# A change to a kernel

A Trainium2 kernel in raw Bass. Each change is traced through the code before it is run; then its result is given, and at the end why.

## The inputs

From the reference program:

~~~python
D_MODEL = 1024
BATCH = 1
SEQ = 512
DEPTH = 1
HEAD_DIM = 64
A_HEADS = 6
A_BRANCHES = ((128, 1), (512, 4), (2048, 16))
B_HEADS = 4
B_KEY_DIM = 32
B_VAL_DIM = 64
B_GATE_RANK = 16
B_GATE_TAU = 16.0
B_CHUNK = 16
C_HEADS = 6
C_BLOCK = 256
C_TOPK = 3
C_QCHUNK = 16
REL_BUCKETS = 32
REL_MAX_DIST = 2048
D_FF = 4 * D_MODEL
EPS = 1e-6
NEG_INF = -1e30
A_WIDTH = A_HEADS * HEAD_DIM
B_QK = B_HEADS * B_KEY_DIM
B_WIDTH = B_HEADS * B_VAL_DIM
C_WIDTH = C_HEADS * HEAD_DIM
MIX_WIDTH = A_WIDTH + B_WIDTH + C_WIDTH
IN_SIZES = (A_WIDTH, A_WIDTH, A_WIDTH, B_QK, B_QK, B_WIDTH, B_WIDTH, B_GATE_RANK, C_WIDTH, C_WIDTH, C_WIDTH)
IN_WIDTH = sum(IN_SIZES)
D_RNN = 1280
RNN_BLOCK = 64
N_RNN_BLOCKS = D_RNN // RNN_BLOCK
CONV_WIDTH = 4
LRU_C = 8.0
N_HEADS_MLA = 16
QK_NOPE = 64
QK_ROPE = 32
V_HEAD = 64
Q_LORA = 384
KV_LORA = 256
ROPE_THETA = 10000.0
Q_BLOCK = 128
D_FF_2 = 2816
FFN_CONV = 3
D_IN = D_RNN + Q_LORA + KV_LORA + QK_ROPE + 2 * D_MODEL
def setup_inputs(seed=0):
    out = dict(first_inputs(seed))
    for name, value in second_inputs(seed + 1).items():
        if name != "x":
            out[name + "_2"] = value
    return out
def setup_inputs(seed=0):
    import zlib
    import numpy as np
    out = dict(_drawn_inputs(seed))
    spreads = {}
    factors = {'norm1_w': 3.622,
     'gla_b_a': 4.137,
     'gla_norm_w': 8.0,
     'norm2_w': 3.366,
     'final_norm_w': 2.829,
     'b_ada_2': 3.409,
     'norm1_g_2': 8.0,
     'conv_b_2': 7.486,
     'b_gate_a_2': 64.0,
     'b_gate_x_2': 64.0,
     'q_norm_g_2': 8.0,
     'w_uq_2': 3.319,
     'kv_norm_g_2': 8.0,
     'norm2_g_2': 8.0,
     'ffn_conv_b_2': 33.593,
     'final_g_2': 7.708}
    for name, (base, spread) in spreads.items():
        noise = np.random.default_rng([zlib.crc32(name.encode()), seed]).standard_normal(out[name].shape)
        drawn = base * np.exp(spread * noise) if base else spread * noise
        out[name] = __import__('jax').numpy.asarray(drawn.astype(out[name].dtype))
    for name, factor in factors.items():
        out[name] = (out[name] * factor).astype(out[name].dtype)
    return out
~~~

## The kernel

This version passes the check below. Parts that the changes do not touch are left out, as marked.

~~~python
import math
from contextlib import ExitStack
import numpy as np
import concourse.bass as bass
from concourse import mybir
F32 = mybir.dt.float32
F32R = mybir.dt.float32r
I32 = mybir.dt.int32
ACT = mybir.ActivationFunctionType
ALU = mybir.AluOpType
AX_X = mybir.AxisListType.X
ds = bass.ds
# ... lines 13 to 15 left out
KT = D_MODEL // P
# ... lines 17 to 38 left out
D_RNN, RNN_BLOCK, CONV_W, LRU_C = 1280, 64, 4, 8.0
RT = D_RNN // P
# ... lines 41 to 103 left out
def repeat(eng, n, body):
    if n == 1:
        body(0)
    elif n > 1:
# ... lines 108 to 114 left out
        self.eng, self.sem, self.before, self.k, self.at, self.inside = eng, sem, 0, 0, 0, False
# ... lines 116 to 121 left out
        self.before, self.k, self.at, self.inside = self.before + self.per * rounds, 0, 0, False
# ... lines 123 to 131 left out
        self.n0, self.b0, self.nb, self.ks = Phase.slots, Phase.blocks, nb, ks
# ... lines 133 to 138 left out
def hybrid_stack(nc, io, out):
    Phase.slots = Phase.blocks = 0
    ctx = ExitStack()
    with ctx:
        sems = {}
        def S(name):
            if name not in sems:
                sems[name] = ctx.enter_context(nc.semaphore(name))
            return sems[name]
# ... lines 148 to 170 left out
        nsp = keep("nsp", [P, 3, RT])
# ... lines 172 to 174 left out
        R = top[0]
# ... lines 176 to 204 left out
        tailH, tailL, rest = R + size([P, RT, SEQ]), R + size(UH.shape) + size([P, RT, SEQ]), R + 2 * size(UH.shape)
# ... lines 206 to 209 left out
        xc, rA, rTh = region([("xc", [P, RT, SEQ], F32), ("rA", [P, 2, SEQ], F32), ("rTh", [P, 2, SEQ], F32)], rest)
# ... lines 211 to 216 left out
        ps = ctx.enter_context(nc.psum_tensor("ps", [P, 8, SEQ], F32))
# ... lines 218 to 225 left out
        gX = Phase(RT)
        gGate = Phase(2 * KT, counted=False)
# ... lines 228 to 244 left out
        for ph, dmas in ([(gB, 1), (gQK, 1), (gV, 1), (gOut, 3)] + [(g, 1) for pair in gFF for g in pair]
                         + [(gX, 1), (gGate, 1), (gLat, 1), (gRope, 3), (gPR, 1), (gHead, 4), (gPM, 1), (gOut2, 1),
# ... lines 247 to 251 left out
        def landed(ph, j, i=0, per=2):
            slot = ph.slot(j)
            k = len([x for x in range(j + 1) if ph.slot(x) == slot])
            return s_raw[slot], i * (16 * loads[ph] * (per // 2)) + (slot_base[ph][slot] + 16 * loads[ph] * k)
# ... lines 256 to 270 left out
        def _(sp):
# ... lines 272 to 292 left out
            for g, names in enumerate(VEC_GROUPS):
                r = 0
                for name, n in names:
                    if name.startswith("ffn_conv_w"):
                        src = io["ffn_conv_w_2"][int(name[-1])]
                    elif name == "conv_w_2":
# ... lines 299 to 411 left out
            stream(gX, 2, RT // 2, cols(w_in2, KT, lambda i, j: 2 * P * i + P * j))
# ... lines 413 to 416 left out
            stream(gGate, 2, 1, cols(w_in2, KT, lambda i, j: COL_GATE + P * j))
            pairs = RT // 2
            def gate_round(i):
                for j in range(2):
                    slot = gGate.slot(j)
                    load(2 * i + (gGate.n0 + 2 + j), slot,
# ... lines 423 to 426 left out
            stream(gGate, 2, KT - pairs, cols(w_in2, KT, lambda i, j: 2 * P * i + (COL_GATE + 2 * P * pairs + P * j)),
                   first=2 * pairs)
            sp.wait_ge(S("rnn_low"), RT)
# ... lines 430 to 461 left out
        def _(pool):
# ... lines 463 to 546 left out
            lows(gX, 2, RT // 2 - 1, first=2)
            lows(gGate, 2, KT)
# ... lines 549 to 565 left out
        def _(act):
            own = Steps(act, S("scalar_steps"))
            A = nc.scalar.activation
            def high(ph, j, n, loaded, kts=KT):
                act.wait_ge(*loaded)
                if not isinstance(n, int) or n >= 2:
                    act.wait_ge(s_mm, n - 1)
                slot = ph.slot(j)
                A(WH[slot][:, 0:kts, :], Wraw[slot][:, 0:kts, :], ACT.Copy).then_inc(s_hi, 1)
            def highs(ph, per, rounds, first=0):
                def body(i):
                    for j in range(per):
                        high(ph, first + j, per * i + (ph.n0 + first + j), landed(ph, first + j, i, per),
                             ph.ks[(first + j) % len(ph.ks)])
                repeat(act, rounds, body)
            def ff_high(ph, j, o, p, at=0):
                per = FF_SLOTS
                sem, v = landed(ph, j)
                high(ph, j, 2 * FF_SLOTS * o + 2 * p + (ph.n0 + j), (sem, 16 * per * o + 16 * p + v))
# ... lines 585 to 635 left out
            def qk_round(i):
                for j in range(4):
                    high(gQK, 2 + j, 4 * i + (gQK.n0 + 2 + j), landed(gQK, 2 + j, i, 4))
# ... lines 639 to 641 left out
            for j in range(4):
                if j < 2:
                    high(gQK, 2 + j, 4 * last + gQK.n0 + 2 + j, landed(gQK, 2 + j, last, 4))
                else:
                    high(gV, j - 2, gV.n0 + j - 2, landed(gV, j - 2))
# ... lines 647 to 651 left out
            for v in range(PAIRS):
                if v + 2 < PAIRS:
                    high(gV, v + 2, gV.n0 + v + 2, landed(gV, v + 2))
# ... lines 655 to 691 left out
            a_step(1, 1)
            def pair(p):
                a_step(2 * p + 2, 0)
                a_step(2 * p + 3, 1, p)
            repeat(act, PAIRS - 1, pair)
            for i in range(TB):
                a_turned(2 * PAIRS - 1, 1, i)
            pair_high("a", PAIRS - 1, actH)
            def out_squares(name, ph, next_high):
                def body(i, last=False):
                    for j in range(2):
                        if last:
                            next_high(j)
                        else:
                            high(ph, 2 + j, 2 * i + (ph.n0 + 2 + j), landed(ph, 2 + j, i))
                        square(name, 2 * i + j, j, (s_ev, 2 * i + (ph.b0 + j + 1)))
                peeled(act, KT // 2 - 1, body)
                body(KT // 2 - 1, True)
            out_squares("n2", gOut, lambda j: ff_high(gFF[0][0], j, 0, 0))
            norm_highs("n2", KT, lambda k: actH[:, k, :])
            A(cact[:], vec[:, VEC["c_2"]:VEC["c_2"] + KT], ACT.Silu).then_inc(S("c_ready"), 1)
            own.done(A(nsp[:, 1, :], vec[:, VEC["lru_param_2"]:VEC["lru_param_2"] + RT], ACT.Abs))
            A(nsp[:, 1, :], nsp[:, 1, :], ACT.Exp, scale=-1.0).then_inc(S("lru_exp"), 1)
            def relu(ph, o, gi, p, j):
                b = 2 * FF_SLOTS * o + 2 * p + (ph.b0 + j)
                f = 2 * KT * o + 2 * p + (KT * gi + j)
                act.wait_ge(s_mm, 2 * FF_SLOTS * o + 2 * p + (ph.n0 + j + 1))
                if not isinstance(f, int) or f >= 2:
                    act.wait_ge(S("hid_squared"), f - 1)
                A(T[j][:], ps[:, ph.bank(j), :], ACT.Relu).then_inc(s_ev_act, 1)
            def square_high(o, gi, p, j):
                f = 2 * KT * o + 2 * p + (KT * gi + j)
                act.wait_ge(S("hid_squared"), f + 1)
                A(UH[:, ds(2 * p + (KT * gi + j), 1), :].rearrange("p a t -> p (a t)"), T[2 + j][:], ACT.Copy
                  ).then_inc(S("hid_high"), 1)
            s_ev_act = S("hid_relu")
            def ff_group(o):
                for gi in range(2):
                    one, two = gFF[gi]
                    nxt = gFF[gi + 1][0] if gi == 0 else None
                    def first(p, one=one, gi=gi):
                        for j in range(2):
                            ff_high(one, j, o, p + 1)
                            relu(one, o, gi, p, j)
                        for j in range(2):
                            square_high(o, gi, p, j)
                    (repeat if o or gi else peeled)(act, KT // 2 - 1, first)
                    for j in range(2):
                        ff_high(two, j, o, 0)
                        relu(one, o, gi, KT // 2 - 1, j)
                    for j in range(2):
                        square_high(o, gi, KT // 2 - 1, j)
                    last = o == FF_GROUPS // 2 - 1 and gi == 1
                    def second(p, two=two, last=last):
                        for j in range(2):
                            ff_high(two, j, o, p + 1)
                            if last:
                                final_squares(p, j)
                    (peeled if last else repeat)(act, KT // 2 - 1, second)
                    if gi == 0:
                        for j in range(2):
                            ff_high(nxt, j, o, 0)
            def final_squares(p, j):
                there = (S("x_added"), 2 * p + (KT * (FF_GROUPS - 1) + j + 1))
                square("n3", 2 * p + j, j, there)
                square("n4", 2 * p + j, j, there, 2, 4, "final_norm_w")
            ff_group(0)
            for j in range(2):
                ff_high(gFF[0][0], j, 1, 0)
            ff_group(1)
            for j in range(2):
                high(gX, j, gX.n0 + j, landed(gX, j))
                final_squares(KT // 2 - 1, j)
            act.wait_ge(S("mod_ready"), 1)
            norm_highs("n4", KT, lambda k: actH[:, k, :], lambda k: mod[:, k:k + 1])
            def bias_at(name, t, j):
                return vec[:, ds(t + (VEC[name] + j), 1)]
            def rnn_sigmoids(t, j):
                act.wait_ge(S("rnn_gated"), t + (j + 1))
                if not isinstance(t, int) or t > 0:
# ... lines 772 to 778 stand in the diff
                    A(rA[:, j, :], T[j][:], ACT.Exp).then_inc(S("rnn_a"), 1)
                    A(rTh[:, j, :], T[j][:], ACT.Tanh, scale=-1.0).then_inc(S("rnn_tanh"), 1)
# ... lines 781 to 786 stand in the diff
            highs(gX, 2, RT // 2 - 1, first=2)
            highs(gGate, 2, 1)
# ... lines 789 to 795 stand in the diff
                        act.wait_ge(s_mm, 2 * i + (gGate.n0 + j + 1))
                        A(dst[:, ds(2 * i + (j - t0), 1), :].rearrange("p a t -> p (a t)"), ps[:, gGate.bank(j), :],
                          ACT.Sigmoid).then_inc(S("gate_evacuated"), 1)
# ... lines 799 to 805 stand in the diff
                gate_round(gM, KT, rnn=True)(i)
            for i in range(RT // 2, KT):
                gate_round(gM, KT, ahead=i + 1 < KT)(i)
            act.wait_ge(S("rot_angle"), 1)
            A(CS[NOPE:P, :], rott[NOPE:P, :], ACT.Sin).then_inc(S("rot_ready"), 1)
            for b in range(2, QT + KVT):
                high(gLat, b, gLat.n0 + b, landed(gLat, b))
            high(gRope, 0, gRope.n0, landed(gRope, 0))
            act.wait_ge(s_ev, gLat.b0 + QT)
            squares("nq", QT, lambda k: lat[:, k, :])
            def pr_high(n):
                high(gPR, n, gPR.n0 + n, landed(gPR, n), RNN_KS[n % 2])
            pr_high(0)
            root("nq", QT, Q_LORA)
            act.wait_ge(s_ev, gLat.b0 + QT + KVT)
            squares("nkv", KVT, lambda k: lat[:, QT + k, :])
            pr_high(1)
# ... lines 823 to 830 stand in the diff
            repeat(act, KT // 2 - 1, pr_round)
            def head_high(s, par):
                sem, v = landed(gHead, par)
                p = (s - par) // 2 if isinstance(s, int) else None
                high(gHead, par, s + gHead.n0, (sem, 64 * p + v) if p is not None else (sem, (s - par) * 32 + v),
                     QT + KVT)
            def key_evac(s, par):
                act.wait_ge(S("m_kv_made"), s + 1)
                A(Kp[0:NOPE, par, :], ps[0:NOPE, 1, :], ACT.Copy).then_inc(S("m_k_ready"), 1)
            def value_evac(s, par):
                act.wait_ge(S("m_v_turned"), s + 1)
                if not isinstance(s, int) or s >= 2:
                    act.wait_ge(S("m_weighted"), s - 1)
                A(Vp[:, par, :, :], ps[:, 1, 0:TB * VH].rearrange("p (t d) -> p t d", d=VH), ACT.Copy
                  ).then_inc(S("m_v_ready"), 1)
            head_high(0, 0)
            head_high(1, 1)
            key_evac(0, 0)
            value_evac(0, 0)
            def head(s, par, more, ahead, p=None):
                for i in range(TB):
                    exps("m", LP2, s, par, i)
                    if not (isinstance(s, int) and s == 0):
                        turned("m", PT2, s - 1, i)
                    if i == 0 and p is not None:
                        pair_high("m", p, UH)
                if more:
                    key_evac(s + 1, 1 - par)
                if ahead:
                    head_high(s + 2, par)
                if more:
                    value_evac(s + 1, 1 - par)
            head(0, 0, True, True)
            def head_pair(p, before=None):
                head(2 * p + 1, 1, True, True, before)
                head(2 * p + 2, 0, True, True)
            head_pair(0)
            repeat(act, N_MLA // 2 - 3, lambda p: head_pair(p + 1, p))
            head(N_MLA - 3, 1, True, True, N_MLA // 2 - 3)
            head(N_MLA - 2, 0, True, False)
            head(N_MLA - 1, 1, False, False, N_MLA // 2 - 2)
            for i in range(TB):
                turned("m", PT2, N_MLA - 1, i)
            highs(gPM, 2, 1)
            pair_high("m", N_MLA // 2 - 1, UH)
            def merged_high(p, j):
                act.wait_ge(S("merged"), 2 * p + (j + 1))
                A(actH[:, ds(2 * p + j, 1), :].rearrange("p a t -> p (a t)"), T[j][:], ACT.Copy).then_inc(S("merged_high"), 1)
            def pm_round(p):
                for j in range(2):
                    sem, v = landed(gPM, 2 + j)
                    high(gPM, j, 2 * p + (gPM.n0 + 2 + j), (sem, 16 * p + v))
                for j in range(2):
                    merged_high(p, j)
            repeat(act, KT // 2 - 1, pm_round)
            highs(gOut2, 2, 1)
            for j in range(2):
                merged_high(KT // 2 - 1, j)
            out_squares("n5", gOut2, lambda j: high(gUp, j, gUp.n0 + j, landed(gUp, j)))
            act.wait_ge(S("mod_ready"), 2)
            norm_highs("n5", KT, lambda k: actH[:, k, :], lambda k: mod[:, 3 * KT + k:3 * KT + k + 1])
            def up_parts(t, j):
                act.wait_ge(S("up_gate"), t + 1)
                if not isinstance(t, int) or t >= 2:
                    act.wait_ge(S("up_low"), t - 1)
                A(act2[:, j, :], cg[:, j, :], ACT.Silu).then_inc(S("up_silu"), 1)
            def up_high(t, j):
                act.wait_ge(S("up_product"), t + 1)
                A(UH[:, ds(t, 1), :].rearrange("p a t -> p (a t)"), act2[:, j, :], ACT.Copy).then_inc(S("up_high"), 1)
            def up_round(p):
                for j in range(2):
                    for h in range(2):
                        sem, v = landed(gUp, 2 * j + 2 + h)
                        high(gUp, h, 4 * p + (gUp.n0 + 2 * j + 2 + h), (sem, 32 * p + v))
                    up_parts(2 * p + j, j)
                    up_high(2 * p + j, j)
            peeled(act, FT // 2 - 1, up_round)
            for h in range(2):
                high(gUp, h, gUp.n0 + 2 * FT - 2 + h, landed(gUp, 2 * FT - 2 + h))
            up_parts(FT - 2, 0)
            up_high(FT - 2, 0)
            for h in range(2):
                high(gDown, h, gDown.n0 + h, landed(gDown, h), DOWN_KS[h])
# ... lines 914 to 920 left out
            def down_round(i, last=False):
                for j in range(2 * n):
                    if not (last and j >= 2 * n - 2):
                        high(gDown, 2 + j, 2 * n * i + (gDown.n0 + 2 + j), landed(gDown, 2 + j, i, 2 * n), DOWN_KS[(2 + j) % n])
# ... lines 925 to 936 left out
        def _(dve):
# ... lines 938 to 989 left out
            def low(name, k, dstL, dstH, shift):
                dve.wait_ge(*N(name, "high", k + 1))
# ... lines 992 to 1096 left out
            def head(pre, lp, s, par, z, scale, after=None, between=None, at=None):
                for i in range(TB):
# ... lines 1099 to 1101 left out
                    if i == at:
                        between()
# ... lines 1104 to 1116 left out
            def pair(p):
                own.enter(p, 2 * TB)
                a_head(2 * p + 2, 0, p + 1)
                a_head(2 * p + 3, 1, p + 1, between=lambda: pair_low("a", p, actL, actH), at=TB - 1)
# ... lines 1121 to 1140 left out
            own.done(V.tensor_scalar(sp0, vec[:, VEC["lru_param_2"]:VEC["lru_param_2"] + RT], -1.0, 0.0,
# ... lines 1142 to 1213 left out
            def conv(t, j):
                dve.wait_ge(s_mm, t + (gX.n0 + j + 1))
                y = lambda a: xc[:, ds(t + j, 1), a:SEQ].rearrange("p a t -> p (a t)")
                w = lambda k: vec[:, ds(t + (VEC["conv_w_2"] + RT * k + j), 1)]
# ... lines 1218 to 1253 left out
            repeat(dve, RT // 2, x_round)
            own.leave(RT // 2)
# ... lines 1256 to 1263 left out
            repeat(dve, RT // 2, rnn_round)
            own.leave(RT // 2)
            dve.wait_ge(S("rnn_low"), RT)
# ... lines 1267 to 1311 left out
            dve.wait_ge(S("gate_evacuated"), 2 * KT)
# ... lines 1313 to 1325 left out
            def ahead(s, par):
                return lambda: (value_rows(s), query_evac(s, par))
            head("m", LP2, 0, 0, z_m, SC_M, ahead(1, 1))
            def m_low(p):
                return dict(between=lambda: pair_low("m", p, UL, UH), at=1)
            def head_pair(p, low):
                head("m", LP2, 2 * p + 1, 1, z_m, SC_M, ahead(2 * p + 2, 0), **low)
                head("m", LP2, 2 * p + 2, 0, z_m, SC_M, ahead(2 * p + 3, 1))
# ... lines 1334 to 1405 left out
        def _(pe):
# ... lines 1407 to 1544 left out
            def scores(pre, s, i, q, k):
# ... lines 1546 to 1548 left out
                elif not isinstance(s, int) or s > 0:
# ... lines 1550 to 1575 left out
                    scores("a", s, i, lambda i: Qs[q, i * P:(i + 1) * P], lambda n: Ks[q, 0:n])
                    if not (isinstance(s, int) and s == 0):
                        turn("a", LP, s - 1, 1 - par, i, False)
                    if i == 1 and p is not None:
                        a_weigh(s - 2, par, p)
            a_step(0, 0)
            a_step(1, 1)
            def a_pair(p):
                a_step(2 * p + 2, 0, p)
                a_step(2 * p + 3, 1, p)
            repeat(pe, PAIRS - 1, a_pair)
            for i in range(TB):
                turn("a", LP, 2 * PAIRS - 1, 1, i, False)
                if i == 1:
                    a_weigh(2 * PAIRS - 2, 0, PAIRS - 1)
            a_weigh(2 * PAIRS - 1, 1, PAIRS - 1)
            pair_product(gOut, gOut.n0, x_in, lambda k: (S("a_low"), k + 1) if k < PAIRS else (S("gla_low"), k + 1 - PAIRS),
                         lambda j: free(gOut.b0 + j), [*range(PAIRS, KT), *range(PAIRS)])
            products(gOut, 2, KT // 2 - 1, x_in, first=2)
            norm_factors("n2")
            n2 = lambda k: N("n2", "low", k + 1)
            def ada_sums(f):
                pe.wait_ge(S("ada_used"), 1 + KT * (f + 1))
                for m in range(f * ADA_COLS // P, (f + 1) * ADA_COLS // P):
                    mm = MM(ps[:, 3, m:m + 1], adaacc[:, m * P:(m + 1) * P], ones[:, 0:1], start=True, stop=True)
                mm.then_inc(S("ada_summed"), 1)
            def ff_group(o):
                for gi in range(2):
                    one, two = gFF[gi]
                    hid = lambda part, k, gi=gi: (UH, UL)[part][:, KT * gi + k, :]
                    blocks = KT * (2 * o + gi)
                    n = 2 * FF_SLOTS * o
                    def first(p, one=one, blocks=blocks, n=n):
                        for j in range(2):
                            block_product(one, 2 * p + (n + one.n0 + j), j, 0, x_in, 0, None,
                                          [(S("hid_relu"), 2 * p + (blocks + j - 1))])
                    pair_product(one, n + one.n0, x_in, n2, lambda j: [(S("x_added"), blocks - 1 + j) if blocks
                                                                       else (s_ev, gOut.b0 + KT - 1 + j)],
                                 lag=KT if blocks else LAG)
                    if blocks:
                        ada_sums(blocks // KT * 2 - 1)
                    repeat(pe, KT // 2 - 1, lambda p: first(p + 1))
                    def second(p, two=two, hid=hid, blocks=blocks, n=n):
                        for j in range(2):
                            block_product(two, 2 * p + (n + two.n0 + j), j, 0, hid, 0, None,
                                          [(S("x_added"), 2 * p + (blocks + j - 1))])
                    pair_product(two, n + two.n0, hid, lambda k: (S("hid_low"), blocks + k + 1),
                                 lambda j: [(S("hid_relu"), blocks + KT - 1 + j)])
                    ada_sums(blocks // KT * 2)
                    repeat(pe, KT // 2 - 1, lambda p: second(p + 1))
            ff_group(0)
            ff_group(1)
            keep_clock(11)
            norm_sum("n3")
            norm_sum("n4", 4, 4)
            ada_sums(2 * FF_GROUPS - 1)
            spread("n3", N("n3", "power", 1))
            spread("n4", (S("n4_scale"), 1), 4, 3)
            keep_clock(7)
            n4 = lambda k: N("n4", "low", k + 1)
            pair_product(gX, gX.n0, x_in, n4, lambda j: [(S("x_added"), KT * FF_GROUPS - 1 + j)], lag=LAG)
            products(gX, 2, RT // 2 - 1, x_in, first=2)
            def rnn_gate(t, j):
                pe.wait_ge(S(f"rnn_weights{j}"), t * 32 + 64)
                pe.wait_ge(s_ev, t + (gX.b0 + j + 1))
                if not isinstance(t, int) or t > 0:
                    pe.wait_ge(S("rnn_sig"), 2 * t + (2 * j - 2))
                x = xc[:, ds(t + j, 1), :].rearrange("p a t -> p (a t)")
                MM(ps[:, 2 + 2 * j, :], BDa[:, j, :], x, start=True, stop=True)
                MM(ps[:, 3 + 2 * j, :], BDx[:, j, :], x, start=True, stop=True).then_inc(S("rnn_gated"), 1)
            def gate_round(i, rnn):
                for j in range(2):
                    if isinstance(i, int) and i == 0:
                        prev = [(s_ev, gX.b0 + RT - 1 + j)]
                    else:
                        prev = [(S("gate_evacuated"), 2 * i + (j - 1))]
                    block_product(gGate, 2 * i + (gGate.n0 + j), j, 0, x_in, 0, None, prev)
                    if rnn:
                        rnn_gate(2 * i, j)
            pairs = RT // 2
# ... lines 1656 to 1662 stand in the diff
            mean_square("nq", QT)
            products(gRope, 1, 1, x_in, evac=seen)
            mean_square("nkv", KVT, 3)
            pe.wait_ge(S("rnn_low"), RT)
            products(gPR, 2, KT // 2, y_in, evac=seen)
            pe.wait_ge(*N("nkv", "low", KVT))
            pe.wait_ge(s_ev, gPR.b0 + KT)
            def head_products(s, par):
                pe.wait_ge(s_lo, s + (gHead.n0 + 1))
                slot = gHead.slot(par)
                if not isinstance(s, int) or s > 0:
                    pe.wait_ge(S("m_v_ready"), s)
                for k in range(KVT):
                    mm = three(ps[:, 1, :], WH[slot][:, QT + k, :], WL[slot][:, QT + k, :], actH[:, QT + k, :], actL[:, QT + k, :],
                               k == 0, k == KVT - 1)
                mm.then_inc(S("m_kv_made"), 1)
                if not isinstance(s, int) or s > 0:
                    pe.wait_ge(S("m_q_ready"), s)
                for k in range(QT):
                    mm = three(ps[:, 0, :], WH[slot][:, k, :], WL[slot][:, k, :], actH[:, k, :], actL[:, k, :],
                               k == 0, k == QT - 1)
                mm.then_inc(s_mm, 1)
            def head_values(s):
                pe.wait_ge(S("m_k_ready"), s + 1)
                pe.wait_ge(S("m_v_rows"), s + 1)
                for t in range(TB):
                    mm = MM(ps[:, 1, t * VH:(t + 1) * VH], Vf[NOPE:P, t * P:(t + 1) * P], ident[NOPE:P, NOPE:P],
                            start=True, stop=True)
                mm.then_inc(S("m_v_turned"), 1)
            def m_weigh(s, par, p):
                pe.wait_ge(S("m_v_ready"), s + 1)
                weigh("m", PT2, s, par, p, lambda k: Vp[:, par, k, :])
            def m_head(s, par, p=None, more=True):
                pe.wait_ge(S("m_q_ready"), s + 1)
                pe.wait_ge(S("m_k_ready"), s + 1)
                for i in range(TB):
                    scores("m", s, i, lambda i: Qp[:, par, i * P:(i + 1) * P], lambda n: Kp[:, par, 0:n])
                    if p is not None:
                        turn("m", LP2, s - 1, 1 - par, i, True)
                if more:
                    head_products(s + 1, 1 - par)
                if p is not None:
                    m_weigh(s - 1, 1 - par, p)
                if more:
                    head_values(s + 1)
            pe.wait_ge(S("krot_ready"), 2)
            head_products(0, 0)
            head_values(0)
            m_head(0, 0)
            def m_pair(p):
                m_head(2 * p + 1, 1, p)
                m_head(2 * p + 2, 0, p)
            repeat(pe, N_MLA // 2 - 1, m_pair)
            m_head(N_MLA - 1, 1, N_MLA // 2 - 1, more=False)
            for i in range(TB):
                turn("m", LP2, N_MLA - 1, 1, i, True)
            m_weigh(N_MLA - 1, 1, N_MLA // 2 - 1)
            keep_clock(11, 3)
            pair_product(gPM, gPM.n0, y_in, lambda k: (S("m_low"), k + 1),
                         lambda j: [(S("m_q_ready"), N_MLA), (S("m_v_ready"), N_MLA)])
            products(gPM, 2, KT // 2 - 1, y_in, first=2, evac=seen)
            pair_product(gOut2, gOut2.n0, x_in, lambda k: (S("merged_low"), k + 1), lambda j: seen(gOut2.b0 + j))
            products(gOut2, 2, KT // 2 - 1, x_in, first=2, evac=seen)
            norm_factors("n5")
            def up_round(p):
                for h in range(2):
                    block_product(gUp, 2 * p + (gUp.n0 + h), h, 0, x_in, 0, None, [(S(("up_gate", "up_value")[h]), p)])
            pair_product(gUp, gUp.n0, x_in, lambda k: N("n5", "low", k + 1), lambda j: [(s_ev, gOut2.b0 + KT - 1 + j)],
                         lag=LAG)
            repeat(pe, FT - 1, lambda p: up_round(p + 1))
            def turn_rows(k, par):
                pe.wait_ge(S("y_scaled"), k + 1)
                if not isinstance(k, int) or k >= 2:
                    pe.wait_ge(S("rows_turned"), k - 1)
                for t in range(TB):
                    mm = nc.tensor.transpose(ps[:, 4 + par, t * P:(t + 1) * P], yout[:, par, t * P:(t + 1) * P], ident)
                mm.then_inc(S("y_turned"), 1)
            def down_round(i):
                n = len(DOWN_KS)
                for j in range(2):
# ... lines 1743 to 1776 left out
~~~

## The check

Each version is built for the chip and then run in the instruction-level simulator with its race detector on. The run must end, and the outputs must be finite and agree with the reference within bounds. A version can fail by a data race, a semaphore race, a deadlock, NaN or inf, wrong values, a read of memory that it has not written, or a refusal by the build. The simulator fills memory that was never written with NaN and refuses most reads of bytes that still belong to an earlier tile.

## Change 1, to the kernel above

~~~diff
--- before.py
+++ after.py
@@ -772,7 +772,7 @@
                     act.wait_ge(S("rnn_low"), t + (j - 1))
                 A(T[j][:], ps[:, 2 + 2 * j, :], ACT.Sigmoid, bias=bias_at("b_gate_a_2", t, j)).then_inc(S("rnn_sig"), 1)
                 A(T[2 + j][:], ps[:, 3 + 2 * j, :], ACT.Sigmoid, bias=bias_at("b_gate_x_2", t, j)).then_inc(S("rnn_sig"), 1)
-            def rnn_rest(t):
+            def rnn_rest(t, between):
                 marks = []
                 for j in range(2):
                     act.wait_ge(S("rnn_loga"), t + (j + 1))
@@ -781,6 +781,7 @@
                 for j in range(2):
                     act.wait_ge(S("rnn_m2"), t + (j + 1))
                     A(rTh[:, j, :], rTh[:, j, :], ACT.Sqrt).then_inc(S("rnn_mult"), 1)
+                between()
                 for j in range(2):
                     act.wait_ge(S("rnn_state"), t + (j + 1))
                     A(UH[:, ds(t + j, 1), :].rearrange("p a t -> p (a t)"), T[j][:], ACT.Copy).then_inc(S("rnn_high"), 1)
@@ -789,7 +790,9 @@
             def gate_round(dst, t0, rnn=False, ahead=True):
                 def body(i):
                     for j in range(2):
-                        if ahead:
+                        if j == 0 and not (isinstance(i, int) and (i == 0 or i > RT // 2)):
+                            pass
+                        elif ahead:
                             high(gGate, 2 + j, 2 * i + (gGate.n0 + 2 + j), landed(gGate, 2 + j, i))
                         else:
                             high(gLat, j, gLat.n0 + j, landed(gLat, j))
@@ -799,7 +802,7 @@
                         if rnn:
                             rnn_sigmoids(2 * i, j)
                     if rnn:
-                        rnn_rest(2 * i)
+                        rnn_rest(2 * i, lambda: high(gGate, 4, 2 * i + (gGate.n0 + 4), landed(gGate, 4, i)))
                 return body
             peeled(act, KT // 2, gate_round(gR, 0, rnn=True))
             for i in range(KT // 2, RT // 2):
@@ -823,8 +826,8 @@
             root("nkv", KVT, KV_LORA, Vf, 3)
             norm_highs("nq", QT, lambda k: actH[:, k, :])
             pr_high(2)
+            pr_high(3)
             norm_highs("nkv", KVT, lambda k: actH[:, QT + k, :])
-            pr_high(3)
             def pr_round(i):
                 for j in range(4):
                     high(gPR, j, 4 * i + (gPR.n0 + 4 + j), landed(gPR, 4 + j, i, 4), RNN_KS[j % 2])
@@ -1656,7 +1659,7 @@
             peeled(pe, pairs, lambda i: gate_round(i, True))
             repeat(pe, KT - pairs, lambda i: gate_round(i + pairs, False))
             y_in = lambda part, k: (UH, UL)[part][:, k, :]
-            pe.wait_ge(S("gate_evacuated"), 2 * KT)
+            pe.wait_ge(S("gate_evacuated"), 2 * KT - 1)
             seen = lambda b: [(s_ev, b - 1)]
             products(gLat, 2, (QT + KVT) // 2, x_in, evac=seen)
             products(gLat, 1, 1, x_in, first=QT + KVT - 1, evac=seen)
~~~

### Trace

1. Hunks in order.
- Hunk 1: `rnn_rest` gains `between`.
- Hunk 2: `between()` runs on ACT after the Sqrt pair and before the `rnn_state` waits.
- Hunk 3: `gate_round` skips its j=0 `high` unless i is the integer 0 or above RT//2 = 5.
- Hunk 4: the `between` call is `high(gGate, 4, 2*i + (gGate.n0 + 4), ...)`. It touches WH, Wraw, `s_hi`, `s_raw` and `s_mm`.
- Hunk 5: `pr_high(3)` moves ahead of the nkv highs.
- Hunk 6: PE waits for `gate_evacuated` 2*KT-1 = 15 instead of 16 before the gLat products, which write PSUM.

2. Is every gGate block converted once and in order? `highs(gGate, 2, 1)` gives 0, 1. Round 0 gives 2, 3, then 4 from `between`. Round 1 skips j=0, gives 5, then 6. Round 3 gives 9, 10. Round 4 (rnn) gives 11, 12. Round 5 is not above 5, so it skips, then gives 13. Round 6 gives 14, 15. Round 7 has `ahead` false and gives gLat 0, 1. All 16 appear in ascending order, so `s_hi` keeps its meaning.

3. Is the raw-weight wait value right? With one use of each slot per round, `landed(gGate, 4, i)` counts three uses plus i, the same as `landed(gGate, 2, i+1)`, which counts two plus i+1. The values agree.

4. Can the early high deadlock? At round i it waits `s_mm >= gGate.n0+2i+3`, so product 2i+2 must finish. That product needs high 2i+2, issued by the previous `between` (or by round 0's j=0), and `gate_evacuated >= 2i+1`. ACT has reached 2i+2 by then. Ahead of it on PE is `rnn_gate(2i, 1)`, which waits `rnn_sig >= 4i`, reached in the previous round. In middle round 2, high 8 needs product 6 and evacuation count 5, while ACT stands at 6. In last round 4, high 12 needs product 10 and count 9, while ACT stands at 10. Load 2i+4 needs the earlier block 2i+2 to be split. The SP weight-load lines beside it are left out, but `rnn_gated` through 2i+2 is already reached at this point. No cycle shows in the printed lines.

5. Does the moved `pr_high(3)` wait on something behind nkv? It needs `s_mm >= gPR.n0+2`, weight blocks 0 and 1. PE issues `products(gPR, ...)` before `pe.wait_ge(*N("nkv", "low", KVT))`, and highs 0 and 1 are already issued. RNN_KS alternates with n%2, so blocks 0 and 1 appear to be two parts of one output, the one `pr_high(2)` already needed started. SP's PR loads and DVE's evacuations are left out. No cycle is visible.

6. What did the wait of 16 protect? The last gate round on ACT, i=7, j=1, runs `high(gLat, 1, ...)`, waits for product 15, then reads `ps[:, gGate.bank(j), :]` through the Sigmoid and raises `gate_evacuated` to 16. PE's own gate rule is `2*i + (j-1)`: block b waits for count b-1, a two-bank rotation. Continued into gLat, block 0 needs 15 and block 1 needs 16.

7. Does another wait supply count 16 for gLat block 1? `seen = lambda b: [(s_ev, b - 1)]` gives `s_ev >= gLat.b0` for it. gGate is built with `counted=False`, and its evacuations increment `gate_evacuated`, never `s_ev`. Hence the gX evacuations alone meet that wait.

8. Could the weights order it? gLat 1 needs its high and low. The high is issued on ACT before the Sigmoid of gate block 15, so its `s_hi` can rise while that Sigmoid has not read the bank. It waits `s_mm >= gLat.n0`, meaning product 15 is complete, which proves the write and not the read. The Pool low follows that same high. The DVE wait for 2*KT does not help, since gLat 1 waits for nothing that DVE does after it.

9. Do the banks coincide? The Phase body is left out. The uncounted gGate should leave gLat with the same `b0`, and both waits have a lag of two, so gLat 1 takes gate block 15's bank. Were parity reversed, gLat 0 would strike it instead. The Trainium skill on PSUM says a TensorE write and a ScalarE read in one bank and quadrant at once are a collision, and that banks must be guarded by semaphores. The matmuls of gLat 0 only delay the write; they do not order it after the Sigmoid.

10. Weighing: the early highs and the moved PR high keep their counts and close. The shortened wait leaves ACT's read of the last gate block and PE's write of gLat block 1 in the same bank unordered. The time gap may keep the values right, but a detector based on ordering should report it. The forecast is a data race.

Verdict before the run: it fails with a data race (chance of passing: 8 in 100).

### Result

The version failed with a data race.

~~~text
PsumBankConflict: PSUM bank conflict (core 0): PE WRITE(ps) and the earlier Activation READ(ps) both use PSUM bank 0, partitions 0-31, and nothing orders them: the earlier instruction is Activation instruction #462 and engine PE is only synchronized with Activation instructions through #461.
Prior Instruction I-3505 : ACT Activation wait:S[block_multiplied]>=123 out=[dt.float32@gM_108_set+3584:[[4096, 128], [1, 512]]] in=[dt.float32@ps_set:[[4096, 128], [1, 512]], 0, 1, 0] func=ActivationFunctionType.Sigmoid  update:S[gate_evacuated]++1
Current Instruction I-9737 :  PE Matmult wait:S[block_evacuated]>=R[PE_tmp_9734] out=[dt.float32@ps_set:[[4096, 128], [1, 512]]] in=[dt.float32r@actH_50_set:[[4096, 128], [1, 512]], dt.float32r@WH0_54_set:[[1024, 128], [1, 128]]] start_tensor_calc=True stop_tensor_calc=False tile_size=(128, 128) tile_position=(0, 0) 
~~~

## Trying a fix

Steps 6 to 9 found this fault: ACT instruction #462 is the Sigmoid of gate block 15, PE is synchronized only through #461, and the PE write to bank 0 is gLat block 1. The repair can make PE wait for count 16, `2 * KT`, before that write; restoring the shortened wait does so.

~~~diff
--- before.py
+++ after.py
@@ -1660,5 +1660,5 @@
             repeat(pe, KT - pairs, lambda i: gate_round(i + pairs, False))
             y_in = lambda part, k: (UH, UL)[part][:, k, :]
-            pe.wait_ge(S("gate_evacuated"), 2 * KT - 1)
+            pe.wait_ge(S("gate_evacuated"), 2 * KT)
             seen = lambda b: [(s_ev, b - 1)]
             products(gLat, 2, (QT + KVT) // 2, x_in, evac=seen)
~~~

Count 16 comes only from the last gate Sigmoid, so both gLat blocks now write after every gate bank has been read. ACT reaches that Sigmoid without any gLat product: its gLat highs ahead of it need at most product 15, so no cycle arises. The early gate highs and the moved `pr_high(3)` stay. The remaining risk is a hidden fault in their left-out partners on the load and low sides, which steps 2 to 5 could not fully see. Chance of passing: 88 in 100.

The patched version passed the check.

The run confirms that count 16 closes the conflict and that the early gate highs and the moved `pr_high(3)` pass with it; no hunk was tested alone, and the patched version was not run on a chip. The patch cures the fault. It gives up hunk 6's overlap: gLat block 0, which needs only 15, waits for 16 too. That the writer is gLat block 1 is inferred, as the Phase body is left out.

## Why change 1 failed

The message and the Trainium skill's PSUM page give the same rule: two engines on one bank and quadrant need ordering. Before the change, the wait for `2 * KT` gave it. On a chip a real overlap would raise an error and could corrupt the read. The 24 matmuls of gLat 0, if each `three` is three matmuls, and the wait for block 1's low part leave time, so actual harm is unclear (not run).

The trace in hindsight. Steps 6 to 8 decided it, and they hold.

Step 9 guessed the bank, since the Phase body is left out. The result settles that the read and the write share bank 0, but not by name that the writer is gLat 1. Steps 4 and 5 rested partly on left-out SP and DVE lines. The patched version keeps the early highs and the moved `pr_high(3)` and passes, which settles those doubts as far as the check goes.

To carry over. When the count of a wait is lowered, list the accesses whose increments it no longer covers, here among them one PSUM read, and look for another wait that orders each of them before the next conflicting access, here the bank's next write. A weight copy issued ahead of that read on the same engine proves nothing of the read.
